# A change to a kernel

A Trainium2 kernel in raw Bass. Each change is traced through the code before it is run; then its result is given, and at the end why.

## The inputs

From the reference program:

~~~python
D_MODEL = 2048
BATCH = 1
SEQ = 512
DEPTH = 1
HEAD_DIM = 128
MIX_W = D_MODEL
RET_HEADS = (MIX_W // 2) // HEAD_DIM
RET_W = RET_HEADS * HEAD_DIM
RET_CHUNK = 128
DSA_HEADS = (MIX_W // 2) // HEAD_DIM
DSA_KV_HEADS = 2
DSA_W = DSA_HEADS * HEAD_DIM
DSA_KV_W = DSA_KV_HEADS * HEAD_DIM
IDX_HEADS = 16
IDX_DIM = 64
TOPK_MAX = 256
Q_BLOCK = 128
D_FF = 4 * D_MODEL
N_MOD = 6
IN_SPLITS = (RET_W, RET_W, RET_W, RET_W,
             DSA_W, DSA_KV_W, DSA_KV_W,
             IDX_HEADS * IDX_DIM, IDX_DIM, IDX_HEADS)
IN_WIDTH = sum(IN_SPLITS)
EPS = 1e-6
kernel_name = "hybrid_retention_dsa_adaln_block"
_drawn_inputs = setup_inputs
def setup_inputs(seed: int = 0) -> dict:
    key = jax.random.key(seed)
    ks = jax.random.split(key, 16)
    nrm = jax.random.normal
    f32 = jnp.float32
    return {
        "x": nrm(ks[0], (BATCH, SEQ, D_MODEL), f32),
        "c": nrm(ks[1], (BATCH, D_MODEL), f32),
        "w_ada": nrm(ks[2], (DEPTH, D_MODEL, N_MOD * D_MODEL), f32) * (0.5 * D_MODEL ** -0.5),
        "b_ada": nrm(ks[3], (DEPTH, N_MOD * D_MODEL), f32) * 0.01,
        "norm1_g": 1.0 + 0.02 * nrm(ks[4], (DEPTH, D_MODEL), f32),
        "norm2_g": 1.0 + 0.02 * nrm(ks[5], (DEPTH, D_MODEL), f32),
        "w_in": nrm(ks[6], (DEPTH, D_MODEL, IN_WIDTH), f32) * (D_MODEL ** -0.5),
        "ret_beta": 1.0 + 0.02 * nrm(ks[7], (DEPTH, RET_W), f32),
        "q_norm_g": 1.0 + 0.02 * nrm(ks[8], (DEPTH, HEAD_DIM), f32),
        "k_norm_g": 1.0 + 0.02 * nrm(ks[9], (DEPTH, HEAD_DIM), f32),
        "idx_k_norm_g": 1.0 + 0.02 * nrm(ks[10], (DEPTH, IDX_DIM), f32),
        "dsa_beta": 1.0 + 0.02 * nrm(ks[11], (DEPTH, DSA_W), f32),
        "w_out": nrm(ks[12], (DEPTH, MIX_W, D_MODEL), f32) * (MIX_W ** -0.5),
        "w_mlp1": nrm(ks[13], (DEPTH, D_MODEL, D_FF), f32) * (D_MODEL ** -0.5),
        "w_mlp2": nrm(ks[14], (DEPTH, D_FF, D_MODEL), f32) * (D_FF ** -0.5),
    }
def setup_inputs(seed=0):
    import zlib
    import numpy as np
    out = dict(_drawn_inputs(seed))
    spreads = {}
    factors = {'b_ada': 3.281,
     'norm1_g': 8.0,
     'norm2_g': 21.226,
     'ret_beta': 36.558,
     'q_norm_g': 8.0,
     'k_norm_g': 8.0,
     'idx_k_norm_g': 8.0,
     'dsa_beta': 25.912}
    for name, (base, spread) in spreads.items():
        noise = np.random.default_rng([zlib.crc32(name.encode()), seed]).standard_normal(out[name].shape)
        drawn = base * np.exp(spread * noise) if base else spread * noise
        out[name] = __import__('jax').numpy.asarray(drawn.astype(out[name].dtype))
    for name, factor in factors.items():
        out[name] = (out[name] * factor).astype(out[name].dtype)
    return out
~~~

## The kernel

This version passes the check below. Parts that the changes do not touch are left out, as marked.

~~~python
import math
import numpy as np
import concourse.bass as bass
from concourse import mybir
F32 = mybir.dt.float32
F32R = mybir.dt.float32r
ALU = mybir.AluOpType
ACT = mybir.ActivationFunctionType
AX = mybir.AxisListType
P = 128
L = 512
D = 2048
NB = L // P
KT = D // P
FF = 4 * D
HEADS = 8
KV = 2
PER_KV = HEADS // KV
HW = HEADS * P
IDX_HEADS, IDX_DIM = 16, 64
TOPK = L // 4
EPS = 1e-6
DROP = -3.0e38
TAKEN = -3.4e38
COL_RQ, COL_RK, COL_RV, COL_RG = 0, HW, 2 * HW, 3 * HW
COL_DQ = 4 * HW
COL_DK = COL_DQ + HW
COL_IQ = COL_DK + 2 * KV * P
COL_IK = COL_IQ + IDX_HEADS * IDX_DIM
SMALL = IDX_DIM + IDX_HEADS
HI, LO = 0, 1
PASSES = ((HI, HI), (HI, LO), (LO, HI))
V_C, V_N1, V_N2, V_RB, V_DB, V_QG, V_KG, V_IG, V_ROWS = 0, 16, 32, 48, 56, 64, 65, 66, 67
C_ID, C_CAUSAL, C_NEG, C_ONES, C_COS, C_SIN, C_QDEC, C_KDEC, C_END = (
    0, 128, 256, 384, 512, 768, 1024, 1056, 1088)
U_SMALL, U_IQ, U_LOOP, PER_G = 4, 5, 7, 10
IQ_EARLY = 3
EARLY = 4 * P + IQ_EARLY * P
LATE = P + SMALL
IQ_ORDER = (0, 1, 2, 7, 3, 4, 5, 6)
Q_SMALL, Q_IQ = 4 * U_SMALL, 4 * U_IQ
U_WO = U_LOOP + KV * PER_G
U_MLP = U_WO + 8
PER_C = 8
STEPS = FF // 1024
# ... lines 46 to 59 stand in the diff
        return
    eng.wait_ge(sem, value)
class Steps:
    def __init__(self, eng, sem):
        self.eng, self.sem, self.n = eng, sem, 0
    def step(self, ins):
        ins.then_inc(self.sem, 1)
        self.n += 1
    def link(self, ins):
        self.step(ins)
        self.eng.wait_ge(self.sem, self.n)
    def wait(self):
        self.eng.wait_ge(self.sem, self.n)
def build(nc, x, vecs, b_ada, consts, w_ada, w_in, w_out, w_mlp1, w_mlp2, out):
    base = 16512
    def at(name, offset, shape, dt=F32):
        return nc.alloc_sbuf_tensor_at(name, shape, dt, offset=base + offset)
    h = at("h", 0, [P, KT, 2, L], F32R)
    raw = at("raw", 65536, [P, 2, 4096])
    w_hi = at("w_hi", 98304, [P, 4, 1024], F32R)
    w_lo = at("w_lo", 114688, [P, 4, 1024], F32R)
    XR = 131072
    resid = at("resid", XR, [P, KT, L])
    iqT = at("iqT", XR, [P, 8, L])
    y_raw = at("y_raw", XR, [P, HEADS, L])
    kT = at("kT", XR + 16384, [P, KV, L])
    v_nat = at("v_nat", XR + 20480, [P, NB, KV * P])
    qT = at("qT", XR + 24576, [P, PER_KV, L])
    RB = XR + 32768
    con = at("con", RB, [P, C_END])
    cursor = [RB + 4 * C_END]
    def small(name, *shape):
        t = at(name, cursor[0], [P, *shape])
        cursor[0] += -(-4 * math.prod(shape) // 32) * 32
        return t
    bias_cols = small("bias_cols", 6 * KT)
    vec = small("vec", V_ROWS + 1)
    mod = small("mod", 6 * KT)
    gain = small("gain", 2, KT)
    csilu = small("csilu", 2, KT)
    half = small("half", 8)
    mx = small("mx", 8)
    sums = small("sums", 8)
    ms = small("ms", 16)
    m8 = small("m8", 8)
    bn6 = small("bn6", NB, 6)
    bn2 = small("bn2", NB, 2)
    w_idx = small("w_idx", NB, IDX_HEADS)
    RC = RB + 4352 + 2048
    acc = at("acc", RC, [P, 2, L])
    ada = at("ada", RC + 4096, [P, 2, 1024])
    score = at("score", RC + 12288, [P, 1280])
    pT = at("pT", RC + 12288, [P, 1280])
    masks = at("masks", RC + 17408, [P, 1280])
    nat = at("nat", RC + 22528, [P, NB, L])
    prob = at("prob", RC + 22528, [P, 1280])
    k_nat = at("k_nat", RC + 22528, [P, NB, KV * P])
    ik_nat = at("ik_nat", RC + 26624, [P, NB, IDX_DIM])
    ik2 = at("ik2", RC + 27648, [P, NB, 2, IDX_DIM])
    ikT = at("ikT", RC + 30720, [P, L])
    v_cur = at("v_cur", RC + 32768, [P, NB, P])
    rstd1 = at("rstd1", RC + 32768, [P, L])
    x_junk = at("x_junk", RC + 12288, [P, D])
    rows = at("rows", RC + 20480, [P, 2, P])
    rot = at("rot", RC + 34816, [P, 2, 256])
    junk = at("junk", RC + 34816, [P, L])
    stage = at("stage", RC + 36864, [P, 2, L])
    tmp1 = at("tmp1", RC + 36864, [P, 2, L])
    diag1 = at("diag1", RC + 36864, [P, NB, P])
    x_nat = at("x_nat", 65536 + 16384, [P, 2, D])
    first = [at("ada_first0", 12 * 4096, [P, 2048]), at("ada_first1", 14 * 4096, [P, 2048]),
             at("ada_first2", RC + 4096, [P, 2048]), at("ada_first3", RC + 22528, [P, 2048])]
    ret = at("ret", RC, [P, 3, 4, NB, P])
    qkT = at("qkT", RC + 24576, [P, 2, L])
    innerT = at("innerT", RC + 28672, [P, L])
    state = at("state", RC + 30720, [P, 3, P])
# ... lines 136 to 162 left out
    rows_turned, rows_taken = sem("rows_turned"), sem("rows_taken")
    half_set, silu_exp, silu_ready = sem("half_set"), sem("silu_exp"), sem("silu_ready")
    x_turned, x_taken = sem("x_turned"), sem("x_taken")
    x_squared = sem("x_squared")
    diag_ready, rstd_spread = sem("diag_ready"), sem("rstd_spread")
    ms_ready, rstd_ready = sem("ms_ready"), sem("rstd_ready")
    scale_used, shift_used = sem("scale_used"), sem("shift_used")
    ada_scaled = sem("ada_scaled")
    ada_used = [sem("ada_used_vector"), sem("ada_used_gpsimd")]
    mod_summed, mod_taken = sem("mod_summed"), sem("mod_taken")
    t_ready, h_hi, h_ready = sem("t_ready"), sem("h_hi"), sem("h_ready")
    ik_ready, ik_turned, ikT_ready = sem("ik_ready"), sem("ik_turned"), sem("ikT_ready")
    k_ready, k_turned, kT_ready = sem("k_ready"), sem("k_turned"), sem("kT_ready")
    iq_ready, idx_done, idx_taken = sem("iq_ready"), sem("idx_done"), sem("idx_taken")
    idx_added = sem("idx_added")
    q_ready, q_turned, qT_ready = sem("q_ready"), sem("q_turned"), sem("qT_ready")
    rg_exp, stage_ready = sem("rg_exp"), sem("stage_ready")
    logits_done, logits_ready = sem("logits_done"), sem("logits_ready")
    exp_done, p_ready, p_turned, pT_ready = sem("exp_done"), sem("p_ready"), sem("p_turned"), sem("pT_ready")
    pv_done, y_ready = sem("pv_done"), sem("y_ready")
    yd_hi, yd_ready = sem("yd_hi"), sem("yd_ready")
    qk_turned, qkT_ready = sem("qk_turned"), sem("qkT_ready")
    state_done, state_ready = sem("state_done"), sem("state_ready")
    inner_done, inner_ready = sem("inner_done"), sem("inner_ready")
    o_done, z_ready, z_turned = sem("o_done"), sem("z_ready"), sem("z_turned")
    yr_hi, yr_ready = sem("yr_hi"), sem("yr_ready")
    added = sem("added")
    ss_ready, ss_summed = sem("ss_ready"), sem("ss_summed")
    t2_ready, h2_hi, h2_ready = sem("t2_ready"), sem("h2_hi"), sem("h2_ready")
    relu_done, sq_ready, mid_hi, mid_ready = sem("relu_done"), sem("sq_ready"), sem("mid_hi"), sem("mid_ready")
    out_turned, out_ready = sem("out_turned"), sem("out_ready")
    dve_step, pool_step = sem("dve_step"), sem("pool_step")
    w_in_v = w_in.rearrange("(k p) n -> p k n", p=P)
    w_out_v = w_out.rearrange("(k p) n -> p k n", p=P)
    w1_v = w_mlp1.rearrange("(k p) n -> p k n", p=P)
    w2_v = w_mlp2.rearrange("(k p) n -> p k n", p=P)
    ada_v = w_ada.rearrange("(k p) n -> p k n", p=P)
    def unit_source(u):
        if u < U_SMALL:
            return w_in_v[:, 4 * u:4 * u + 4, COL_DK:COL_DK + EARLY]
        if u == U_SMALL:
            return w_in_v[:, :, COL_IK - P:COL_IK + SMALL]
        if u < U_LOOP:
            k, col = 8 * (u - U_IQ), COL_IQ + IQ_EARLY * P
        elif u < U_WO:
            g, m = divmod(u - U_LOOP, PER_G)
            first_col = {GR_DQ: COL_DQ, GR_RG: COL_RG, GR_RQ: COL_RQ, GR_RK: COL_RK, GR_RV: COL_RV}[m // 2]
            k, col = 8 * (m % 2), first_col + 512 * g
        else:
            half_, v = divmod(u - U_WO, 4)
            return w_out_v[:, 8 * (1 - half_):8 * (2 - half_), 512 * v:512 * v + 512]
        return w_in_v[:, k:k + 8, col:col + 512]
    def is_tiles(u):
        return U_IQ <= u < U_LOOP or u >= U_WO
    def raw_chunk(u, j):
        slot = raw[:, u % 2, :]
        if u <= U_SMALL:
            width = 4 * LATE if u == U_SMALL else EARLY
            return slot[:, width * j:width * j + width]
        if is_tiles(u):
            return slot.rearrange("p (k n) -> p k n", k=8)[:, :, P * j:P * j + P]
        return slot[:, 1024 * j:1024 * j + 1024]
    def split_chunk(w, u, j):
        if u <= U_SMALL:
            return w[:, j, 0:4 * LATE if u == U_SMALL else EARLY]
        if is_tiles(u):
            return w[:, j, :].rearrange("p (k n) -> p k n", k=8)
        return w[:, j, :]
    def span(i):
        return P * (i + 1)
    MASK_AT = [0, 128, 384, 768]
    SCORE_AT = [0, 0, 256, 640]
    LOGIT_AT = [(0, 0), (1, 0), (0, 128), (2, 0)]
    TURN_AT = [(0, 0), (1, 0), (2, 0), (1, 384)]
    PT_AT = [0, 512, 896, 1152]
    TURN_ORDER = (0, 1, 3, 2)
# ... lines 239 to 252 stand in the diff
        def _(sp):
            def ada_piece(n, k):
                piece, col = 4 * n + k, 2 * D + 512 * n
                if piece == 0:
                    sp.wait_ge(scale_used, 16)
                for used in ada_used:
                    need(sp, used, piece)
                sp.dma_start(ada[:].rearrange("p e (k n) -> p (e k) n", k=2),
                             ada_v[:, 4 * k:4 * k + 4, col:col + 512]).then_inc(ada_landed, 16)
            def store(g, gr, tb):
                use = 12 * g + 4 * (gr - 1) + tb
                sp.wait_ge(stage_ready, use + 1)
                sp.dma_start(ret_dram[gr - 1, P * tb:P * tb + P, 512 * g:512 * g + 512],
                             stage[:, use % 2, :]).then_inc(ret_stored[use % 2], 16)
            def store_v(g):
                sp.wait_ge(v_taken, 4 * g + 4)
                sp.dma_start(ret_dram[3, :, 512 * g:512 * g + 512].rearrange("(b p) n -> p b n", p=P),
                             nat[:]).then_inc(v_stored, 16)
            def load_head(k):
                g = k // 4
                if k < 3:
                    sp.wait_ge(y_ready, HEADS)
                    sp.wait_ge(mod_taken, 8 + ADA_ACCS)
                else:
                    sp.wait_ge(z_ready, k - 2)
                for s in range(2):
                    sp.wait_ge(ret_stored[s], 96 * (g + 1))
                sp.wait_ge(v_stored, 16 * (g + 1))
                for kind in range(4):
                    sp.dma_start(ret[:, k % 3, kind], ret_dram[kind, :, P * k:P * k + P]
                                 .rearrange("(b p) d -> p b d", p=P)).then_inc(ret_landed[k % 3], 16)
            def slot(q):
                if Q_LOOP <= q < Q_WO:
                    g, r = divmod(q - Q_LOOP, PER_GQ)
                    if 16 <= r < 20:
                        store(g, GR_RG, r - 16)
                    if r in (23, 31):
                        for tb in range(NB):
                            store(g, GR_RQ if r == 23 else GR_RK, tb)
                    if r == 39:
                        store_v(g)
                for n, k in ada_pieces_at(q + 1):
                    ada_piece(n, k)
            def after_unit(u):
                if u == U_WO - 1:
                    for k in range(3):
                        load_head(k)
                    sp.wait_ge(yd_ready, HEADS)
                    sp.wait_ge(xT_stored, 16)
                    sp.dma_start(resid[:], xT_dram).then_inc(resid_landed, 16)
                for k in {U_WO: (3,), U_WO + 1: (4, 5), U_WO + 2: (6, 7)}.get(u, ()):
                    load_head(k)
            def load_unit(u):
                need(sp, lo_done, 4 * (u - 1))
                rows, width = (4, EARLY) if u < U_SMALL else (KT, LATE) if u == U_SMALL else (8, 512)
                dst = raw[:, u % 2, 0:rows * width].rearrange("p (k n) -> p k n", k=rows)
                sp.dma_start(dst, unit_source(u)).then_inc(raw_landed[u % 2], 16)
            def first_piece(cc, t):
                s, sec = divmod(t, 2)
                need(sp, shift_used if sec else scale_used, 4 * cc + s - 1)
                col = D * (1 - sec) + 512 * cc
                sp.dma_start(first[t % 4][:].rearrange("p (k n) -> p k n", k=4),
                             ada_v[:, 4 * s:4 * s + 4, col:col + 512]).then_inc(first_landed[t % 4], 16)
            sp.dma_start(con[:], consts).then_inc(const_landed, 16)
            for s in range(2):
                sp.dma_start(x_nat[:, s, :], x[P * s:P * s + P, :]).then_inc(x_landed[s], 16)
            for t in range(4):
                first_piece(0, t)
            for s in range(2):
                sp.wait_ge(x_turned, 4 * s + 4)
                sp.wait_ge(x_squared, s + 1)
                sp.dma_start(x_nat[:, s, :], x[P * (s + 2):P * (s + 3), :]).then_inc(x_landed[s], 16)
            for t in range(4, 8):
                first_piece(0, t)
            load_unit(0)
            for cc in range(1, 4):
# ... lines 329 to 341 left out
                    slot(q)
                after_unit(u - 2)
            with sp.Fori(0, STEPS) as c:
                for m in range(PER_C):
                    u = U_MLP + m
                    sp.wait_ge(lo_done, 4 * (u - 1) + 4 * PER_C * c)
                    if m < 4:
                        a, hf = divmod(m, 2)
                        src = w1_v[:, 8 * hf:8 * hf + 8, bass.ds(1024 * c + 512 * a, 512)]
                    else:
                        src = w2_v[:, bass.ds(8 * c, 8), 512 * (m - 4):512 * (m - 3)]
                    sp.dma_start(raw[:, u % 2, :].rearrange("p (k n) -> p k n", k=8),
                                 src).then_inc(raw_landed[u % 2], 16)
        @block.scalar
        def _(act):
            def split_hi(u, j, trip=0):
                need(act, chunk_used, 4 * (u - 1) + j + 1 + 4 * PER_C * trip)
                if j == 0:
                    act.wait_ge(raw_landed[u % 2], 16 * (u // 2 + 1) + 16 * (PER_C // 2) * trip)
                act.activation(split_chunk(w_hi, u, j), raw_chunk(u, j), ACT.Copy).then_inc(hi_done, 1)
            def h_high(kt):
                act.wait_ge(t_ready, kt + 1)
                act.activation(h[:, kt, HI, :], tmp1[:, kt % 2, :], ACT.Identity,
                               bias=mod[:, kt:kt + 1]).then_inc(h_hi, 1)
            def softmax_exp(hd):
                act.wait_ge(logits_ready, hd + 1)
                for i in range(NB):
                    at_ = MASK_AT[i]
                    act.activation(prob[:, at_:at_ + span(i)], prob[:, at_:at_ + span(i)], ACT.Exp,
                                   bias=mx[:, 4 + i:5 + i], accum_out=sums[:, i:i + 1]).then_inc(exp_done, 1)
            def take_pT(hd):
                for kb in TURN_ORDER:
                    (bank, col), width = TURN_AT[kb], L - P * kb
                    act.wait_ge(p_turned, 3 * hd + bank + 1)
                    act.activation(pT[:, PT_AT[kb]:PT_AT[kb] + width], pa[:, bank, col:col + width],
                                   ACT.Copy).then_inc(pT_ready, 1)
            def take_iq(tile, place, bank, q):
                act.wait_ge(chunk_used, q + 1)
                if place == 0:
                    act.wait_ge(xT_stored, 16)
                    act.wait_ge(h_ready, KT)
                act.activation(iqT[:, tile, :], bank, ACT.Copy).then_inc(iq_ready, 1)
            def take_group(g, group, done):
                for tb in range(NB):
                    if tb < 3:
                        act.wait_ge(proj_done, 3 * (1 + group + 5 * g) + tb + 1)
                    else:
                        act.wait_ge(chunk_used, Q_LOOP + PER_GQ * g + 8 * group + 8)
                    if tb == 0 and group == 0:
                        need(act, v_stored, 16 * g)
                        act.wait_ge(ik_turned, 1)
                    if tb == 0 and group == 1:
                        act.wait_ge(q_turned, 4 * g + 4)
                    if tb == 0 and group == 4:
                        act.wait_ge(p_turned, 12 * g + 12)
                    act.activation(nat[:, tb, :], pj[:, tb, :], ACT.Copy).then_inc(done, 1)
            def before_split(q):
                if Q_LOOP <= q < Q_WO:
                    g, r = divmod(q - Q_LOOP, PER_GQ)
                    if r in (7, 15):
                        take_group(g, r // 8, proj_free)
                    if r == 39:
                        take_group(g, 4, v_taken)
            def scale_ada(n, k):
                act.wait_ge(ada_landed, 16 * (4 * n + k + 1))
                for i in range(2):
                    tile = ada[:, 1, 512 * i:512 * i + 512]
                    act.activation(tile, tile, ACT.Copy,
                                   scale=csilu[:, 0, 4 * k + 2 + i:4 * k + 3 + i]).then_inc(ada_scaled, 1)
            def gate_exp(g, tb):
                use = 12 * g + tb
                act.wait_ge(proj_free, 12 + 16 * g + tb + 1)
                need(act, ret_stored[use % 2], 16 * (use // 2))
                act.activation(stage[:, use % 2, :], nat[:, tb, :], ACT.Exp, scale=-1.0).then_inc(rg_exp, 1)
            def index_relu(n):
                i, hh = ITEMS[n]
                act.wait_ge(idx_done, n + 1)
# ... lines 419 to 426 stand in the diff
                if q == Q_IQ - 1:
                    take_iq(IQ_ORDER[3], 3, pa[:, 3, :], q)
                if Q_IQ + 4 <= q < Q_LOOP:
                    j = q - Q_IQ - 4
                    take_iq(IQ_ORDER[4 + j], 4 + j, pj[:, j, :], q)
                for n in items_at(q):
                    index_relu(n)
                if Q_LOOP <= q < Q_WO:
                    g, r = divmod(q - Q_LOOP, PER_GQ)
                    for tb in {15: (0, 1), 17: (2,), 18: (3,)}.get(r, ()):
                        gate_exp(g, tb)
                    if r in LOGITS_AT:
# ... lines 439 to 444 stand in the diff
                    for t in range(HEADS):
                        act.activation(h[:, 8 + t, HI, :], y_raw[:, t, :], ACT.Copy).then_inc(yd_hi, 1)
                if Q_WO <= q < Q_WO + 16 and q % 2 == 0:
                    for b in range(2):
                        act.wait_ge(qk_turned, q - Q_WO + b + 1)
                        act.activation(qkT[:, b, :], pa[:, b, :], ACT.Copy).then_inc(qkT_ready, 1)
                if Q_WO + 3 <= q < Q_WO + 16 and q % 2:
                    retention_hi((q - Q_WO - 3) // 2)
                if q == Q_WO + 15:
                    retention_hi(7)
            def retention_hi(k):
                act.wait_ge(z_turned, k + 1)
                act.activation(h[:, k, HI, :], pa[:, 0, :], ACT.Copy,
                               scale=vec[:, V_RB + k:V_RB + k + 1]).then_inc(yr_hi, 1)
            act.dma_start(rows[0:96, 0, :], b_ada).then_inc(rows_landed, 16)
            act.dma_start(rows[0:V_ROWS, 1, :], vecs).then_inc(rows_landed, 16)
            act.wait_ge(rows_taken, 2)
            act.activation(csilu[:, 1, :], vec[:, V_C:V_C + KT], ACT.Exp, scale=-1.0).then_inc(silu_exp, 1)
            for tb in range(NB):
                act.wait_ge(x_landed[tb % 2], 16 * (tb // 2 + 1))
                need(act, x_squared, tb)
                act.activation(x_junk[:], x_nat[:, tb % 2, :], ACT.Square,
                               accum_out=ms[:, tb:tb + 1]).then_inc(x_squared, 1)
                for q in range(4):
                    act.wait_ge(x_turned, 4 * tb + q + 1)
                    act.activation(resid[:, 4 * q:4 * q + 4, P * tb:P * tb + P],
                                   pj[:, q, :].rearrange("p (k t) -> p k t", k=4), ACT.Copy).then_inc(x_taken, 1)
            for q in range(4):
                split_hi(0, q)
            for cc in range(4):
                for m in range(4):
                    h_high(4 * cc + m)
                for q in range(4 * cc + 4, 4 * cc + 8):
                    split_hi(q // 4, q % 4)
                    slot(q - 4)
            for q in range(20, Q_MLP):
                before_split(q - 4)
                split_hi(q // 4, q % 4)
                slot(q - 4)
            for j in range(4):
                split_hi(U_MLP, j)
            for kt in range(KT):
                act.wait_ge(t2_ready, kt + 1)
                act.activation(h[:, kt, HI, :], relu[:, kt % 2, :], ACT.Identity,
                               bias=mod[:, 48 + kt:49 + kt]).then_inc(h2_hi, 1)
            def relu_tile(n, c):
                a, j = divmod(n, 4)
                act.wait_ge(chunk_used, 4 * (U_MLP + 2 * a + 1) + j + 1 + 32 * c)
                if isinstance(c, int) and c == 0 and n < 2:
                    act.wait_ge(h2_ready, KT)
                else:
                    act.wait_ge(sq_ready, 8 * c + n - 1)
                act.activation(relu[:, n % 2, :], (pa if a else pj)[:, j, :], ACT.Relu).then_inc(relu_done, 1)
            def mid_high(n, c):
                act.wait_ge(sq_ready, 8 * c + n + 1)
                act.activation(mid[:, n, HI, :], sq[:, n % 2, :], ACT.Copy).then_inc(mid_hi, 1)
            def output(t):
                act.wait_ge(out_turned, t + 1)
                need(act, out_stored[t % 2], 16 * (t // 2))
                act.activation(out_nat[:, t % 2, :], (pa if t // 4 % 2 else pj)[:, t % 4, :],
                               ACT.Copy).then_inc(out_ready, 1)
                act.wait_ge(out_ready, t + 1)
                act.dma_start(out[:, P * t:P * t + P].rearrange("(b p) d -> p b d", p=P),
                              out_nat[:, t % 2, :].rearrange("p (b d) -> p b d", b=NB)).then_inc(out_stored[t % 2], 16)
            def mlp_step(c, from_chunk, last=False):
                for qn in range(from_chunk, 32):
                    split_hi(U_MLP + qn // 4, qn % 4, c)
                    if 8 <= qn < 12 or 16 <= qn < 20:
                        n = qn - 8 if qn < 12 else qn - 12
                        relu_tile(n, c)
                        if n > 0:
                            mid_high(n - 1, c)
                        if n == 7:
                            mid_high(n, c)
                    if last and qn > 20:
                        output(qn - 21)
# ... lines 521 to 530 left out
        def _(pool):
# ... lines 532 to 560 left out
            def slot(q):
                for n, k in ada_pieces_at(q):
# ... lines 563 to 587 left out
        def _(dve):
# ... lines 589 to 722 left out
            def index_item(n):
                i, hh = ITEMS[n]
# ... lines 725 to 758 left out
                use = 12 * g + tb
                s_ = stage[:, use % 2, :]
                dve.wait_ge(rg_exp, 4 * g + tb + 1)
                own.link(dve.tensor_scalar(s_, s_, 1.0, None, ALU.add))
                own.link(dve.reciprocal(s_, s_))
                dve.tensor_tensor(s_, s_, nat[:, tb, :], ALU.mult).then_inc(stage_ready, 1)
            def take_rotated(g, gr):
                dec = C_QDEC if gr == GR_RQ else C_KDEC
                for tb in range(NB):
                    use = 12 * g + 4 * (gr - 1) + tb
                    x3 = pj[:, tb, :].rearrange("p (h d two) -> p h d two", h=4, two=2)
                    s3 = stage[:, use % 2, :].rearrange("p (h d two) -> p h d two", h=4, two=2)
                    cos = con[:, C_COS + 64 * tb:C_COS + 64 * tb + 64].unsqueeze(1).to_broadcast([P, 4, 64])
                    sin = con[:, C_SIN + 64 * tb:C_SIN + 64 * tb + 64].unsqueeze(1).to_broadcast([P, 4, 64])
                    r0 = rot[:, 0, :].rearrange("p (h d) -> p h d", h=4)
                    r1 = rot[:, 1, :].rearrange("p (h d) -> p h d", h=4)
                    bank_ready(U_LOOP + PER_G * g + 2 * gr + 1, 1 + gr + 5 * g, tb)
                    own.step(dve.tensor_tensor(r0, x3[:, :, :, 0], cos, ALU.mult))
                    own.link(dve.tensor_tensor(r1, x3[:, :, :, 1], sin, ALU.mult))
                    need(dve, ret_stored[use % 2], 16 * (use // 2))
                    own.step(dve.tensor_tensor(s3[:, :, :, 0], r0, r1, ALU.subtract))
                    own.wait()
                    own.step(dve.tensor_tensor(r0, x3[:, :, :, 0], sin, ALU.mult))
                    dve.tensor_tensor(r1, x3[:, :, :, 1], cos, ALU.mult).then_inc(proj_free, 1)
                    own.wait()
                    dve.wait_ge(proj_free, 8 + 16 * g + 4 * gr + tb + 1)
                    own.link(dve.tensor_tensor(s3[:, :, :, 1], r0, r1, ALU.add))
                    sh = stage[:, use % 2, :].rearrange("p (h d) -> p h d", h=4)
                    d_ = con[:, dec + 8 * tb + 4 * g:dec + 8 * tb + 4 * g + 4].unsqueeze(2).to_broadcast([P, 4, P])
                    dve.tensor_tensor(sh, sh, d_, ALU.mult).then_inc(stage_ready, 1)
            def masked_logits(hd):
                for i in (0, 2, 1, 3):
                    bank, col = LOGIT_AT[i]
                    dve.wait_ge(logits_done, 3 * hd + bank + 1)
                    own.step(dve.tensor_tensor_reduce(
                        prob[:, MASK_AT[i]:MASK_AT[i] + span(i)], pa[:, bank, col:col + span(i)],
                        masks[:, MASK_AT[i]:MASK_AT[i] + span(i)], 1.0, -3.0e38, ALU.add, ALU.max, mx[:, i:i + 1]))
                own.wait()
                dve.tensor_scalar(mx[:, 4:8], mx[:, 0:4], -1.0, None, ALU.mult).then_inc(logits_ready, 1)
            def normalise(hd):
                dve.wait_ge(exp_done, 4 * hd + 4)
                own.link(dve.reciprocal(sums[:, 4:8], sums[:, 0:4]))
                for i in range(NB):
                    p_i = prob[:, MASK_AT[i]:MASK_AT[i] + span(i)]
                    dve.tensor_scalar(p_i, p_i, sums[:, 4 + i:5 + i], None, ALU.mult).then_inc(p_ready, 1)
            def take_y(hd):
                dve.wait_ge(pv_done, hd + 1)
                dve.tensor_scalar(y_raw[:, hd, :], pa[:, 3, :], vec[:, V_DB + hd:V_DB + hd + 1], None,
                                  ALU.mult).then_inc(y_ready, 1)
            def later_piece(n, k):
                piece = 4 * n + k
                dve.wait_ge(ada_landed, 16 * (piece + 1))
                if k > 0:
                    dve.wait_ge(ada_used[0], piece)
                for i in range(2):
                    src, c_col = ada[:, 0, 512 * i:512 * i + 512], csilu[:, 0, 4 * k + i:4 * k + i + 1]
                    if k == 0 and i == 0:
                        own.link(dve.tensor_scalar(acc[:, 0, :], src, c_col, None, ALU.mult))
                    elif i == 0:
                        own.link(dve.scalar_tensor_tensor(acc[:, 0, :], src, c_col, acc[:, 0, :], ALU.mult, ALU.add))
                    else:
                        dve.scalar_tensor_tensor(acc[:, 0, :], src, c_col, acc[:, 0, :], ALU.mult,
                                                 ALU.add).then_inc(ada_used[0], 1)
            rounds_done = 0
            for q in range(Q_WO):
                for n in ada_sum_at(q - 1):
                    take_mod(n)
                if q == Q_SMALL - 1:
                    take_kv()
                if q == Q_SMALL + 1:
                    scale_k()
                if q == Q_SMALL + 2:
                    take_kT()
                if q == Q_IQ - 1:
                    take_small()
                if q == Q_IQ + 1:
# ... lines 835 to 840 stand in the diff
                    g, r = divmod(q - Q_LOOP, PER_GQ)
                    if r == 7:
                        square_q(g)
                    if r in (9, 10):
                        scale_q(g, (0, 1) if r == 9 else (2, 3))
                    if r == Q_TURN_AT:
                        take_qT(g)
                    if 16 <= r < 20:
                        silu_gate(g, r - 16)
                    if r == 18:
                        own.step(dve.tensor_copy(v_cur[:], v_nat[:, :, P * g:P * g + P]))
                        if g == 0:
                            own.step(dve.tensor_copy(masks[:, 0:P], neg))
                        own.wait()
                    if r in (23, 31):
                        take_rotated(g, GR_RQ if r == 23 else GR_RK)
                    if r in OUTS_AT:
                        take_y(4 * g + OUTS_AT.index(r))
                    if r in LOGITS_AT:
                        masked_logits(4 * g + LOGITS_AT.index(r))
                    if r - 1 in LOGITS_AT:
                        normalise(4 * g + LOGITS_AT.index(r - 1))
                if Q_TOPK <= q < Q_TOPK + len(ROUNDS):
# ... lines 864 to 871 stand in the diff
                dve.wait_ge(yd_hi, t + 1)
                dve.tensor_tensor(h[:, 8 + t, LO, :], y_raw[:, t, :], h[:, 8 + t, HI, :].bitcast(F32),
                                  ALU.subtract).then_inc(yd_ready, 1)
            def add_out(v, last):
                t = v % KT
                dve.wait_ge(chunk_used, 4 * U_WO + v + 1)
                if v == 0:
                    dve.wait_ge(resid_landed, 16)
                if last:
                    dve.wait_ge(added, v - KT + 1)
                dve.scalar_tensor_tensor(resid[:, t, :], pj[:, t % 4, :], mod[:, 2 * KT + t:2 * KT + t + 1],
                                         resid[:, t, :], ALU.mult, ALU.add).then_inc(added, 1)
                if last:
                    dve.wait_ge(added, v + 1)
                    if t == 0:
                        own.link(dve.tensor_tensor(ss[:], resid[:, t, :], resid[:, t, :], ALU.mult))
                    else:
                        own.link(dve.tensor_tensor(sq[:, 0, :], resid[:, t, :], resid[:, t, :], ALU.mult))
                        if t < KT - 1:
                            own.link(dve.tensor_tensor(ss[:], ss[:], sq[:, 0, :], ALU.add))
                        else:
                            dve.tensor_tensor(ss[:], ss[:], sq[:, 0, :], ALU.add).then_inc(ss_ready, 1)
            def ret_state(k):
                dve.wait_ge(state_done, k + 1)
                dve.tensor_copy(state[:].rearrange("p a b -> p (a b)"), pa[:, 2, 0:3 * P]).then_inc(state_ready, 1)
            def ret_inner(k):
                dve.wait_ge(inner_done, k + 1)
                dve.tensor_tensor(innerT[:].rearrange("p (n c) -> p n c", n=NB),
                                  pa[:, 3, :].rearrange("p (n c) -> p n c", n=NB),
                                  causal.unsqueeze(1).to_broadcast([P, NB, P]), ALU.mult).then_inc(inner_ready, 1)
            def ret_norm(k):
                dve.wait_ge(o_done, k + 1)
                for n in range(NB):
                    own.step(dve.bn_stats(bn6[:, n, :], pa[:, 3, P * n:P * n + P]))
                own.wait()
                for n in range(NB):
                    own.step(dve.bn_aggr(bn2[:, n, :], bn6[:, n, :]))
                own.wait()
                dve.tensor_scalar(ms[:, 0:NB], bn2[:, :, 1], EPS, None, ALU.add).then_inc(ms_ready, 1)
                dve.wait_ge(rstd_ready, 6 + k)
                for n in range(NB):
                    own.step(dve.tensor_scalar(z[:, n, :], pa[:, 3, P * n:P * n + P], bn2[:, n, 0:1], ms[:, n:n + 1],
                                               ALU.subtract, ALU.mult))
                own.wait()
                dve.tensor_tensor(z[:], z[:], ret[:, k % 3, 0], ALU.mult).then_inc(z_ready, 1)
            def ret_low(k):
                dve.wait_ge(yr_hi, k + 1)
                dve.scalar_tensor_tensor(h[:, k, LO, :], pa[:, 0, :], vec[:, V_RB + k:V_RB + k + 1],
                                         h[:, k, HI, :].bitcast(F32), ALU.mult, ALU.subtract).then_inc(yr_ready, 1)
            for r in range(16):
                add_out(r, False)
                k, odd = divmod(r, 2)
                if not odd:
                    if k > 0:
                        ret_norm(k - 1)
                    ret_state(k)
                else:
                    ret_inner(k)
                    if k > 0:
                        ret_low(k - 1)
            ret_norm(7)
            ret_low(7)
            for r in range(16, 32):
                add_out(r, True)
            dve.wait_ge(ss_summed, 1)
            dve.tensor_scalar(ms[:, 0:NB], pa[:, 2, 0:NB], 1.0 / D, EPS, ALU.mult, ALU.add).then_inc(ms_ready, 1)
            spread(ms, diag2, 14)
            dve.wait_ge(rstd_spread, 2)
            for kt in range(KT + 1):
                if kt < KT:
                    modulate(kt, 1, resid, pa[:, 2, :], relu, 3 * KT, t2_ready, h2_hi, h2_ready, 0)
                if kt > 0:
                    modulate(kt - 1, 1, resid, pa[:, 2, :], relu, 3 * KT, t2_ready, h2_hi, h2_ready, 1)
            def mlp_step(c, last):
                for n in range(9):
                    if n < 8:
# ... lines 948 to 958 left out
                for t in range(KT):
                    v, j = divmod(t, 4)
# ... lines 961 to 967 left out
        def _(pe):
            def product(dst, lhs, rhs, start, stop):
                for n, (a, b) in enumerate(PASSES):
# ... lines 971 to 1096 left out
            def index_item(n):
                i, hh = ITEMS[n]
# ... lines 1099 to 1109 left out
            for q in range(Q_IQ, Q_LOOP):
                hf, j = divmod(q - Q_IQ, 4)
# ... lines 1112 to 1131 left out
            def head_logits(hd):
                g, j = divmod(hd, PER_KV)
# ... lines 1134 to 1160 left out
            for q in range(Q_LOOP, Q_WO):
                g, r = divmod(q - Q_LOOP, PER_GQ)
# ... lines 1163 to 1172 left out
                if r in TURNS_AT:
                    p_transposes(4 * g + TURNS_AT.index(r))
                if r in OUTS_AT:
                    head_out(4 * g + OUTS_AT.index(r))
                if r in LOGITS_AT:
                    head_logits(4 * g + LOGITS_AT.index(r))
                for n in ada_sum_at(q):
                    later_mod(n)
            def ret_turn(k):
# ... lines 1182 to 1185 left out
                for b, kind in enumerate((1, 2)):
# ... lines 1187 to 1217 left out
            for r in range(32):
                half_, t = divmod(r, KT)
# ... lines 1220 to 1225 left out
                if r < 16:
                    k, odd = divmod(r, 2)
# ... lines 1228 to 1249 left out
            def mlp_step(c, final=False):
                for m in range(4):
                    a, hf = divmod(m, 2)
# ... lines 1253 to 1323 left out
~~~

## The check

Each version is built for the chip and then run in the instruction-level simulator with its race detector on. The run must end, and the outputs must be finite and agree with the reference within bounds. A version can fail by a data race, a semaphore race, a deadlock, NaN or inf, wrong values, a read of memory that it has not written, or a refusal by the build. The simulator fills memory that was never written with NaN and refuses most reads of bytes that still belong to an earlier tile. The race detector takes semaphore waits and drains, with what follows from them, as order. Queue order serves between TensorE's matmuls and transposes, except in the row-tile case below; on another engine it does not order a compute instruction's write after an earlier compute instruction's read, whatever the distance. It also counts as data races, when nothing orders them, two engines on one PSUM bank and 32-partition quadrant, reads included; two matmuls from different row tiles of one tiling mode into one bank and quadrant; and two Pool instructions in which different Q7 cores both read or both write the same 16 partitions, the cores being counted from each operand's start partition. A wait on an engine's compute instruction covers its earlier compute instructions. Most reads of SBUF or PSUM bytes last written under another tensor's name are refused, padding included.

## Change 1, to the kernel above

~~~diff
--- before.py
+++ after.py
@@ -46,14 +46,16 @@
 GR_DQ, GR_RG, GR_RQ, GR_RK, GR_RV = range(5)
 Q_LOOP, Q_WO, Q_MLP = 4 * U_LOOP, 4 * U_WO, 4 * U_MLP
 PER_GQ = 4 * PER_G
-LOGITS_AT = (19, 22, 27, 30)
-TURNS_AT = (21, 26, 29, 34)
-OUTS_AT = (22, 27, 30, 35)
+LOGITS_AT = (20, 24, 28, 32)
+TURNS_AT = (23, 27, 30, 35)
+OUTS_AT = (24, 28, 31, 36)
 Q_TURN_AT = 11
-Q_TOPK = 31
-ROUNDS = (4, 4, 4, 4, 3, 3, 3, 3, 4, 3, 3, 3, 3, 2, 2)
-Q_INDEX, ITEMS_PER_Q = 24, 4
-Q_ADA = 17
+Q_TOPK = 30
+ROUNDS = (2, 2, 2, 2, 3, 4, 3, 3, 2, 3, 3, 3, 3, 3, 3, 3, 4)
+Q_INDEX = 24
+INDEX_ITEMS = (6, 6, 6, 6, 4, 4, 4, 4, 4, 4)
+ADA_SLOTS = [(q, q, q + 1, q + 2, q + 3) for q in (17, 21, 25)] + [(29, 29, 30, 30, 31)] \
+    + [(q, q + 1, q + 2, q + 3, q + 4) for q in range(46, 106, 5)]
 ADA_ACCS = 16
 def need(eng, sem, value):
     if isinstance(value, int) and value <= 0:
@@ -239,14 +241,12 @@
     ITEMS = [(i, 2 * t + m) for part in range(2) for i in (1, 2, 3)
              for t in IQ_ORDER[4 * part:4 * part + 4] for m in range(2)]
     def items_at(q):
-        return range(ITEMS_PER_Q * (q - Q_INDEX), ITEMS_PER_Q * (q - Q_INDEX + 1)) \
-            if 0 <= q - Q_INDEX < len(ITEMS) // ITEMS_PER_Q else ()
+        m = q - Q_INDEX
+        return range(sum(INDEX_ITEMS[:m]), sum(INDEX_ITEMS[:m + 1])) if 0 <= m < len(INDEX_ITEMS) else ()
     def ada_pieces_at(q):
-        n, k = divmod(q - Q_ADA, 5)
-        return [(n, k)] if 0 <= n < ADA_ACCS and k < 4 else []
+        return [(n, k) for n, slots in enumerate(ADA_SLOTS) for k in range(4) if slots[k] == q]
     def ada_sum_at(q):
-        n, k = divmod(q - Q_ADA, 5)
-        return [n] if 0 <= n < ADA_ACCS and k == 4 else []
+        return [n for n, slots in enumerate(ADA_SLOTS) if slots[4] == q]
     block = nc.Block()
     with block:
         @block.sync
@@ -419,8 +419,9 @@
                 need(act, idx_added, n - 1)
                 act.activation(stage[:, n % 2, 0:span(i)], pa[:, n % 4, 0:span(i)], ACT.Relu).then_inc(idx_taken, 1)
             def slot(q):
-                for n, k in ada_pieces_at(q):
-                    scale_ada(n, k)
+                if q < Q_TOPK:
+                    for n, k in ada_pieces_at(q):
+                        scale_ada(n, k)
                 if q == Q_SMALL - 1:
                     for t in range(IQ_EARLY):
                         take_iq(t, t, pa[:, t, :], q)
@@ -439,6 +440,9 @@
                         softmax_exp(4 * g + LOGITS_AT.index(r))
                     if r in TURNS_AT:
                         take_pT(4 * g + TURNS_AT.index(r))
+                if q >= Q_TOPK:
+                    for n, k in ada_pieces_at(q):
+                        scale_ada(n, k)
                 if q == Q_WO - 1:
                     act.wait_ge(chunk_used, Q_WO)
                     act.wait_ge(y_ready, HEADS)
@@ -835,6 +839,9 @@
                     scale_small()
                 if q == Q_IQ + 2:
                     take_ikT()
+                if q < Q_TOPK:
+                    for n, k in ada_pieces_at(q):
+                        later_piece(n, k)
                 for n in items_at(q):
                     index_item(n)
                 if q >= Q_LOOP:
@@ -864,8 +871,9 @@
                     for _ in range(ROUNDS[q - Q_TOPK]):
                         topk_round(rounds_done)
                         rounds_done += 1
-                for n, k in ada_pieces_at(q):
-                    later_piece(n, k)
+                if q >= Q_TOPK:
+                    for n, k in ada_pieces_at(q):
+                        later_piece(n, k)
             dve.wait_ge(mod_taken, 8 + ADA_ACCS)
             fold(0, 1, 4 * KT, V_N2, KT)
             for t in range(HEADS):
~~~

### Trace

1. Hunks in order.
- Constants: LOGITS_AT, TURNS_AT and OUTS_AT move (`pa` banks 0-3, `prob`, `pT`, `y_raw`). Q_TOPK and ROUNDS change (`score`, `masks`, `m8`). INDEX_ITEMS replaces ITEMS_PER_Q, and ADA_SLOTS replaces Q_ADA.
- `items_at`, `ada_pieces_at` and `ada_sum_at` read the new tables (`ada`, `acc`, `stage`, `idx_*`, `ada_*`, `mod_*`).
- Scalar `slot`: `scale_ada` stays first for q < 30 and moves behind softmax and `take_pT` for q >= 30.
- Vector loop: `later_piece` moves before `index_item` for q < 30 and stays last for q >= 30.

2. Counts. Q_SMALL=16, Q_IQ=20, Q_LOOP=28, Q_WO=108. ITEMS has 2*3*4*2=48 entries. INDEX_ITEMS sums to 4*6+6*4=48, at q=24..33. ROUNDS has 17 entries: 8, 11, 15, 18, 21, 23, then seven threes to 44, then 48. The old tuple also sums to 48, or 16 per block if the hidden `topk_round` divides evenly by 8. ADA_SLOTS has 3+1+12=16 groups, equal to ADA_ACCS. The last sum is at 105 and `take_mod` follows at 106, inside range(108). All totals hold.

3. Does top-k read a block before its scores are complete? Items 24-31 (i=1) end at q=29, and rounds start at q=30. Items 32-39 (i=2) end at q=31, and round 16 falls at q=36. Items 40-47 (i=3) end at q=33, and round 32 falls at q=42, because 32 rounds are done by the end of q=41. The last round is at q=46. `masks[:, 0:P]` is copied at r=18, q=46, and the first `masked_logits` is at r=20, q=48. The mask is ready in program order on Vector.

4. Are the query tiles there? Items 0-23 use tiles 0,1,2,7, taken at q=15 and q=19. Item 24, at q=28, uses tile 3, taken at q=24; tiles 4,5,6 are taken at 25-27. ACT makes those copies before it reaches q=28. The exact PE wait on `iq_ready` is left out.

5. Two pieces in one q share the single `ada` buffer. Could q=17 lock? SP `slot(16)` issues piece 0, then waits `need(sp, used, 1)` on both counters. ACT `scale_ada(0,0)` then waits for `ada_landed` on (0,1), so Vector and Pool must consume (0,0) first. Vector runs `later_piece(0,0)` in q=17 and Pool's loop is first in its slot. SP gets both increments and issues piece 1.

6. q=25 adds index items. ACT waits in `scale_ada(2,1)` before any `index_relu`, so Vector must reach `later_piece(2,0)` without those relus. The moved block stands before `index_item`, which closes that cycle. q=29 is the same. At q=30 the order flips on both: ACT relus 32-35, then scales; Vector items and rounds, then pieces. `scale_ada(3,3)` waits for Vector's (3,2), which needs only relus already issued. No cycle there.

7. What stands in front of `later_piece` on Vector at double slots 17, 21 and 25? Besides `take_mod` at 21 and 25, `scale_k` at 17 and `scale_small` at 21. They presumably wait for `rstd_ready`. ACT prints no such increment, so it is probably Pool's. If Pool made it in the same slot behind its pieces, a cycle would arise; made at q=16 and q=20, between the squares at 15/19 and the scales at 17/21, none does. Those Pool lines are left out, so no fault can be derived.

8. SP holding back weights while blocked: the load loop is partly left out, but `after_unit(u - 2)` shows slots trail loads by two units. Inside `slot(q-1)` units to (q-1)//4+2 would be loaded, and ACT needs (q+4)//4. For q=17 that is 6 against 5; for q=21, 7 against 6; for q=29, 9 against 8. Weights are ahead.

9. `acc` reuse. Vector writes acc at k=0 with no wait of its own. Sum 20 is taken at 21, before piece (1,0) in q=21; sums 24 and 28 are taken at 25 and 29, again first in the q. Sum 31 precedes piece 46, and from then on each sum at s but the last precedes a piece at s+1. `for n in ada_sum_at(q - 1)` heads the loop, so `take_mod` comes first. Pool's matching wait is not printed.

10. Attention order per group: logits 20, normalise 21, turn 23, out 24, logits 24, normalise 25, turn 27, out 28, logits 28, normalise 29, turn 30, out 31, logits 32, normalise 33, turn 35, out 36. PE runs TURNS, OUTS, LOGITS in one q, and Vector runs `take_y` before `masked_logits`, so q's with both (24, 28) keep the same order. Turn 35 precedes the `nat` refill at r=39, which waits `p_turned, 12*g+12`.

11. `prob` overlies `nat` blocks 0-2. `silu_gate` for tb=3 ends at r=19, and its `own.link` covers the tb=2 read. The first `prob` write is at r=20. `pT` overlies `score`: the last round is at q=46 and `take_pT` at q=51, after `p_turned`, which descends from Vector's normalise.

12. Vector r=31 now has `take_rotated` and then `take_y`. The rotation waits for `ret_stored`; SP's `slot(59)` stores as each stage is ready. The piece before it, in `slot(58)`, waits only for q=58's use. At r=23 (q=51), `slot(50)` issued piece (5,0) before the stores. For g=1 the q's are 91 and 99 with single pieces, likewise free.

13. Sum banks. New sums fall at r=22, 27, 32, 37 in the attention part; outs are at 24, 28, 31, 36, never the same r. `later_mod`'s bank and waits are left out, as are those of `index_item`. During items, the sum at q=24 now follows item 5 (bank 1), where the old one at 26 followed item 11 (bank 3). A guard fixed to the old alignment could miss, but a bank conflict cannot be shown from printed lines. Explicit guards on `mod_taken` would carry over. If sums share bank 3 with the head output, the old sum 28 to out 30 had no ordering from normalise 28 either, which suggests such guards.

14. End: `load_head` waits `y_ready` 8 and `mod_taken` 24. Outs end at q=104 and `take_mod(15)` at q=106, before Vector's own `mod_taken` wait. `y_raw` overlies `iqT`, whose last item is at q=33, against out 0 at q=52.

15. Weighing: no printed fault. The riskiest new access is the second `ada` load inside one q, closed by `need(sp, used, piece)` with `later_piece` ahead of `index_item`. The residual risks are a PSUM bank guard in `later_mod` and Pool's rstd position, both unseen. The forecast is a pass.

Verdict before the run: it passes the check (chance of passing: 73 in 100).

### Result

The version passed the check.

## Why change 1 passed

A near version deadlocked:

~~~text
DeadlockException: Deadlock detected!
simulate(): machine quiescent with 8 timeline(s) still parked — deadlock:
  Core 0: DVE waits for ACT, ACT waits for SP, SP waits for DVE.
  The program has branches, so an instruction said to be still to come may never run.
  Core 0: DVE is stuck at I-3444 (EventSemaphore, just before kernel.py:732): idx_taken (Sem157) is 6 and must be >= 7. ACT I-849 (Activation, kernel.py:420) would add 1, but comes 4 instructions after I-843, where ACT is stuck; 41 more instructions would add to it.
[cut]
~~~

From that version to this one:

~~~diff
--- before.py
+++ after.py
@@ -420,6 +420,7 @@
                 act.activation(stage[:, n % 2, 0:span(i)], pa[:, n % 4, 0:span(i)], ACT.Relu).then_inc(idx_taken, 1)
             def slot(q):
-                for n, k in ada_pieces_at(q):
-                    scale_ada(n, k)
+                if q < Q_TOPK:
+                    for n, k in ada_pieces_at(q):
+                        scale_ada(n, k)
                 if q == Q_SMALL - 1:
                     for t in range(IQ_EARLY):
@@ -440,4 +441,7 @@
                     if r in TURNS_AT:
                         take_pT(4 * g + TURNS_AT.index(r))
+                if q >= Q_TOPK:
+                    for n, k in ada_pieces_at(q):
+                        scale_ada(n, k)
                 if q == Q_WO - 1:
                     act.wait_ge(chunk_used, Q_WO)
@@ -836,4 +840,7 @@
                 if q == Q_IQ + 2:
                     take_ikT()
+                if q < Q_TOPK:
+                    for n, k in ada_pieces_at(q):
+                        later_piece(n, k)
                 for n in items_at(q):
                     index_item(n)
@@ -865,6 +872,7 @@
                         topk_round(rounds_done)
                         rounds_done += 1
-                for n, k in ada_pieces_at(q):
-                    later_piece(n, k)
+                if q >= Q_TOPK:
+                    for n, k in ada_pieces_at(q):
+                        later_piece(n, k)
             dve.wait_ge(mod_taken, 8 + ADA_ACCS)
             fold(0, 1, 4 * KT, V_N2, KT)
~~~

The easiest break is a slot that holds two pieces of the single `ada` buffer and also index items. At q=25 these are pieces (2,0) and (2,1) with items 6 to 11. The sync engine issues piece 9 only when `need(sp, used, piece)` sees 9 on both `ada_used` counters. Vector's ninth increment comes from `later_piece(2,0)`.

The near version kept `scale_ada` ahead of `index_relu` but left `later_piece` behind `index_item`. The message gives the cycle: Vector needs `idx_taken` 7 and has 6, the six relus of q=24. The relu for item 6 stands behind the point where ACT waits for SP, and SP waits for Vector. The part of the message shown names neither SP's wait nor ACT's semaphore; from the code they are likely the `used` wait for 9 and `ada_landed` for 160.

Now, below `Q_TOPK`, `later_piece` precedes `index_item`, so piece 8 is released without any relu of that slot. At q=30 (items 32 to 35, pieces 14 and 15) Vector does items first, and ACT's `scale_ada` follows its relus, so both orders agree again. The old orders together would likely lock there too (not run).

The rule comes from the code and the message: waits on in-order engine streams must form no cycle.

On a chip. No chip run of this version is shown, and a pass in the simulator leaves that open.

The trace in hindsight. The forecast was right. Step 6 decided it: it found the second scale at q=25 waiting on Vector before any relu of that slot, closed it with the moved `later_piece`, and checked the opposite order at q=30. Step 5 supplied the single-buffer rule. The place of Pool's rstd work in step 7, the load order in step 8 and the PSUM guards of `later_mod` in step 13 rested on left-out lines or a guess, as did parts of steps 2, 4 and 9. The pass settles for the simulator that none of these fails the check; it does not show which unseen line guards the sum banks.

To carry over. When two loads of a single buffer are put into one slot, check on every consuming engine that the first load's use does not stand behind work which another engine issues only after the second load has landed.
